# A change to a kernel

A Trainium2 kernel in raw Bass. Each change is traced through the code before it is run; then its result is given, and at the end why.

## The inputs

From the reference program:

~~~python
D_MODEL = 1024
BATCH = 1
SEQ = 512
DEPTH = 1
CHUNK = 64
CONV_W = D_MODEL
CONV_A_K = 3
LRU_W = D_MODEL
LRU_HEADS = 8
LRU_BW = LRU_W // LRU_HEADS
CONV_B_K = 4
LRU_C = 8.0
D_FF = 4 * D_MODEL
N_MOD = 6
N_IN = 3 * CONV_W + 2 * LRU_W + 2 * D_MODEL
EPS = 1e-6
SPLITS = (CONV_W, 2 * CONV_W, 3 * CONV_W, 3 * CONV_W + LRU_W,
          3 * CONV_W + 2 * LRU_W, 3 * CONV_W + 2 * LRU_W + D_MODEL)
kernel_name = "hybrid_shortconv_rglru_sandwich_adaln"
_drawn_inputs = setup_inputs
def setup_inputs(seed: int = 0) -> dict:
    key = jax.random.key(seed)
    ks = jax.random.split(key, 24)
    L, D = DEPTH, D_MODEL
    f32 = jnp.float32
    def nrm(k, shape, scale):
        return jax.random.normal(k, shape, f32) * scale
    u = jax.random.uniform(ks[15], (L, LRU_W), f32, 0.9, 0.999)
    return {
        "x": nrm(ks[0], (BATCH, SEQ, D), 1.0),
        "c": nrm(ks[1], (BATCH, D), 1.0),
        "w_mod": nrm(ks[2], (L, D, N_MOD * D), 0.5 * D ** -0.5),
        "b_mod": nrm(ks[3], (L, N_MOD * D), 0.02),
        "g_pre_mix": 1.0 + nrm(ks[4], (L, D), 0.02),
        "g_post_mix": 1.0 + nrm(ks[5], (L, D), 0.02),
        "w_in": nrm(ks[6], (L, D, N_IN), D ** -0.5),
        "conv_a_w": nrm(ks[7], (L, CONV_A_K, CONV_W), CONV_A_K ** -0.5),
        "conv_a_b": nrm(ks[8], (L, CONV_W), 0.02),
        "w_a_out": nrm(ks[9], (L, CONV_W, D), CONV_W ** -0.5),
        "conv_b_w": nrm(ks[10], (L, CONV_B_K, LRU_W), CONV_B_K ** -0.5),
        "conv_b_b": nrm(ks[11], (L, LRU_W), 0.02),
        "w_gate_r": nrm(ks[12], (L, LRU_HEADS, LRU_BW, LRU_BW), LRU_BW ** -0.5),
        "b_gate_r": nrm(ks[13], (L, LRU_W), 0.02),
        "w_gate_i": nrm(ks[14], (L, LRU_HEADS, LRU_BW, LRU_BW), LRU_BW ** -0.5),
        "b_gate_i": nrm(ks[16], (L, LRU_W), 0.02),
        "lru_lambda": jnp.log(u) - jnp.log1p(-u),
        "w_b_out": nrm(ks[17], (L, LRU_W, D), LRU_W ** -0.5),
        "w_o": nrm(ks[18], (L, D, D), D ** -0.5),
        "g_pre_mlp": 1.0 + nrm(ks[19], (L, D), 0.02),
        "g_post_mlp": 1.0 + nrm(ks[20], (L, D), 0.02),
        "w_mlp_up": nrm(ks[21], (L, D, D_FF), D ** -0.5),
        "w_mlp_down": nrm(ks[22], (L, D_FF, D), D_FF ** -0.5),
    }
def setup_inputs(seed=0):
    import zlib
    import numpy as np
    out = dict(_drawn_inputs(seed))
    spreads = {}
    factors = {'g_pre_mix': 5.911,
     'g_post_mix': 8.0,
     'conv_a_b': 64.0,
     'conv_b_b': 64.0,
     'b_gate_r': 200.0,
     'b_gate_i': 200.0,
     'g_pre_mlp': 28.139,
     'g_post_mlp': 104.964}
    for name, (base, spread) in spreads.items():
        noise = np.random.default_rng([zlib.crc32(name.encode()), seed]).standard_normal(out[name].shape)
        drawn = base * np.exp(spread * noise) if base else spread * noise
        out[name] = __import__('jax').numpy.asarray(drawn.astype(out[name].dtype))
    for name, factor in factors.items():
        out[name] = (out[name] * factor).astype(out[name].dtype)
    return out
~~~

## The kernel

This version passes the check below. Parts that the changes do not touch are left out, as marked.

~~~python
import concourse.bass as bass
from concourse import mybir
from contextlib import ExitStack
def hybrid_layer_kernel(nc, x, c, w_mod, b_mod, g_pre_mix, g_post_mix, w_in, conv_a_w, conv_a_b,
                        w_a_out, conv_b_w, conv_b_b, w_gate_r, b_gate_r, w_gate_i, b_gate_i,
                        lru_lambda, w_b_out, w_o, g_pre_mlp, g_post_mlp, w_mlp_up, w_mlp_down, out):
    f32 = mybir.dt.float32
    f32r = mybir.dt.float32r
    ALU = mybir.AluOpType
    ACT = mybir.ActivationFunctionType
    AX = mybir.AxisListType
    ds = bass.ds
    P = 128
    SEQ, D = x.shape[1], x.shape[2]
    NB = D // P
    TB = SEQ // P
    FB = w_mlp_up.shape[2] // P
    HALF = D // 2
# ... lines 19 to 30 left out
    PRODUCTS, SPLITS = 7, 4
    KHALF = FB // 2
    GROUP = 4
    DGROUPS = KHALF // GROUP
    CHUNKS = 2 * DGROUPS
# ... lines 36 to 42 left out
    w_sums = nc.dram_tensor("w_dn_sums", (4, CHUNKS, P, 2, HALF), f32, kind="Internal").ap()
    x_v = x[0].rearrange("(t p) d -> p t d", p=P)
    out_v = out[0].rearrange("(t p) d -> p t d", p=P)
    COL_B, COL_C, COL_V, COL_XB, COL_G, COL_UA, COL_UB = [j * D for j in range(7)]
    ctx = ExitStack()
    with ctx:
        def sem(name):
            return ctx.enter_context(nc.semaphore(name))
# ... lines 51 to 62 left out
        stat = sb("stat", [P, 16])
        eps_t = sb("eps_t", [P, 1])
        ysum = sb("ysum", [P, 3 * TB])
        zsum = sb("zsum", [P, 3 * TB])
        KIB = 1024
# ... lines 68 to 73 left out
        O_XS, O_HT, O_YA, O_YB, O_RING, O_RAW, O_HM, O_MB, O_MR, O_GS = [
# ... lines 75 to 77 left out
        xs = at("xs", [P, TB, D], O_XS)
# ... lines 79 to 81 left out
        wo2_hi = at("wo2_hi", [P, RING, D], O_HT, f32r)
        wo2_lo = at("wo2_lo", [P, RING, D], O_HT + 16 * KIB, f32r)
# ... lines 84 to 92 left out
        w_hi = at("w_hi", [P, RING, D], O_RING, f32r)
        w_lo = at("w_lo", [P, RING, D], O_RING + 16 * KIB, f32r)
        raw = at("raw", [P, RING, D], O_RAW)
        xnt = at("xnt", [P, NB, SEQ], O_HM)
        hm = at("hm", [P, NB, SEQ], O_HM)
        modb = at("modb", [P, 4 * D], O_MB)
        modb_lo = at("modb_lo", [P, 4 * D], O_MB, f32r)
        modb_hi = at("modb_hi", [P, HALF], O_XS + (NB - 1) * ROW, f32r)
        modb_hi_last = at("modb_hi_last", [P, HALF], O_HT, f32r)
        modraw = at("modraw", [P, 2, 2, HALF], O_MR)
        g_bc = at("g_bc", [P, 2, D], O_MR)
        gel = at("gel", [P, SEQ], O_GS)
        sig_a = at("sig_a", [P, SEQ], O_GS + ROW)
        picked = at("picked", [P, HALF // P, P], O_GS)[:, :, :]
        M0_BUFS = 14
        mod0_raw = [at(f"mod0_raw{b}", [P, 2, 2 * P], off) for b, off in
                    enumerate([O_YB + 2 * KIB * b for b in range(12)] + [O_MR + 2 * KIB * b for b in range(2)])]
        mod0 = at("mod0", [P, 2, D], O_YB + 24 * KIB)
# ... lines 111 to 117 left out
        xc, xc_hi, xc_lo, c_sb, ca, r_t, i_t, t_t, a_t, q_t = [
            at(nm, [P, SEQ], O_YB + ROW * k, f32r if nm in ("xc_hi", "xc_lo") else f32)
            for k, nm in enumerate("xc xc_hi xc_lo c_sb ca r_t i_t t_t a_t q_t".split())]
# ... lines 121 to 125 left out
        y1 = at("y1", [P, D], O_HM)
        xn2 = at("xn2", [P, D], O_HM + 4 * KIB)
        junk = at("junk", [P, D], O_HM + 12 * KIB)
        junk0 = at("junk0", [P, D], O_GS)
# ... lines 130 to 132 left out
        tx_hi = [at(f"tx_hi{i}", [P, NB // 2, TOK], off, f32r)
                 for i, off in enumerate((O_HM, O_HM + 4 * KIB, O_MB, O_MB + 8 * KIB))]
        tx_lo = [at(f"tx_lo{i}", [P, NB // 2, TOK], off, f32r)
                 for i, off in enumerate((O_HM + 8 * KIB, O_HM + 12 * KIB, O_MB + 4 * KIB, O_MR))]
        wop_hi = at("wop_hi", [P, PRODUCTS, QUAD], O_RING, f32r)
        wop_lo = at("wop_lo", [P, PRODUCTS, QUAD], O_RING + 16 * KIB, f32r)
# ... lines 139 to 152 left out
        hd_hi = at("hd_hi", [P, 2, GROUP, TOK], O_HM, f32r)
        hd_lo = at("hd_lo", [P, 2, GROUP, TOK], O_HM + 8 * KIB, f32r)
        raw_y = at("raw_y", [P, CHUNKS, D], O_YB)
        d_p1 = at("d_p1", [P, 2, HALF], O_MB)
        d_u2 = at("d_u2", [P, 2, HALF], O_MB + 4 * KIB)
        d_p5 = at("d_p5", [P, 2, HALF], O_MB + 8 * KIB)
        y2 = at("y2", [P, 2, D], O_MR)
        junk2 = at("junk2", [P, D], O_GS)
        ps = ctx.enter_context(nc.psum_tensor("ps", [P, 8, HALF], f32))
        B_R, B_I, B_T0, B_T1 = 4, 5, 6, 7
        C_GX, C_BS, C_BC, NEARLY = 0, NB, 2 * NB, 3 * NB
        C_GM, C_AB, C_BB, C_BR, C_BI, C_LAM, C_AW = [NEARLY + i * NB for i in range(7)]
        C_BW = C_AW + KA * NB
        NCOL = C_BW + KB * NB
        early = [(C_GX, g_pre_mix[0].rearrange("(b p) -> b p", p=P)),
                 (C_BS, b_mod[0, 0:2 * D].rearrange("(b p) -> b p", p=P))]
# ... lines 169 to 242 left out
        unit_done = sem("unit_done")
# ... lines 244 to 283 left out
        gm_ready = sem("gm_ready")
# ... lines 285 to 289 left out
        y_sq = sem("y_sq")
        y_sqrt = sem("y_sqrt")
        y_gained = sem("y_gained")
        y_rstd = sem("y_rstd")
# ... lines 294 to 313 left out
        prod_done = sem("prod_done")
# ... lines 315 to 323 left out
        d_copied = sem("d_copied")
        d_summed = sem("d_summed")
        hd_hi_ready = sem("hd_hi_ready")
        hd_lo_ready = sem("hd_lo_ready")
        z_out = sem("z_out")
# ... lines 329 to 338 left out
        def wo_count(k):
            return split_count(U_WO) + WO_ORDER.index(k)
# ... lines 341 to 359 left out
        def wait(eng, semaphore, count):
            if not isinstance(count, int) or count > 0:
                eng.wait_ge(semaphore, count)
        def mm3(dst, l_hi, l_lo, r_hi, r_lo, first, last, chained=False):
            nc.tensor.matmul(dst, l_hi, r_hi, start=first, stop=False, skip_group_check=chained)
            nc.tensor.matmul(dst, l_hi, r_lo, start=False, stop=False, skip_group_check=chained)
            return nc.tensor.matmul(dst, l_lo, r_hi, start=False, stop=last, skip_group_check=chained)
        OP_A11, OP_A12, OP_S2, OP_S1, OP_S3, OP_S4, OP_A22 = range(PRODUCTS)
        AFTER_P1, AFTER_P2, AFTER_P6, AFTER_P5, AFTER_P7, AFTER_P3, AFTER_P4 = range(1, PRODUCTS + 1)
        R1 = (4, 7)
# ... lines 370 to 378 stand in the diff
        down_raw = [raw[:, j, :] for j in range(RING)] + [raw_y[:, j, :] for j in RAW_Y]
        down_raw_in = raw_in + rows_in[0:CHUNKS]
        def rows_before(b):
            return 16 * len(range(b, NB * len(GROUPS), M0_BUFS))
        def chunk_count(i):
            turn, slot = divmod(i, RAW_SLOTS)
            return 16 * turn + (raw_count(U_DOWN) if slot < RING else rows_before(slot - RING) + 16)
        def w_dn_part(upper, right, c):
            k = KHALF * upper + 2 * c
            return w_dn_v[:, k:k + 2, right * HALF:(right + 1) * HALF]
        DOWN_PART = {D_A11: (0, 0), D_A12: (1, 0), D_A22: (1, 1)}
        def chunk_rows(i):
            p, c = divmod(i, CHUNKS)
            return w_sums[SUMS.index(p), c] if p in SUMS else w_dn_part(*DOWN_PART[p], c)
        def lane_count(l, n, step):
            return 16 * (2 * n - 1 + step + (l == 0))
        def sum_pieces():
            first = {D_S1: (0, 1), D_S3: (0, 0)}
            added = {D_S1: (1, 1), D_S2: (0, 0), D_S4: (1, 0), D_S3: (0, 1)}
            before = {D_S2: D_S1, D_S4: D_S2}
            for p in SUMS:
                for c in range(CHUNKS):
                    start = w_dn_part(*first[p], c) if p in first else w_sums[SUMS.index(before[p]), c]
                    yield w_sums[SUMS.index(p), c], start, w_dn_part(*added[p], c)
        def hid_part(upper, late, g):
            k = KHALF * upper + GROUP * g
            return hid[:, k:k + GROUP, late * TOK:(late + 1) * TOK]
        HD_PART = {D_A11: (0, 0), D_A12: (1, 0), D_S1: (0, 0), D_S2: (0, 0), D_S3: (0, 1), D_A22: (0, 0), D_S4: (1, 1)}
        HSUM_ORDER = (D_S1, D_S3, D_S2, D_A22)
        def wait_down(eng, p, tb):
            if tb == 0:
                eng.wait_ge(prod_done, PRODUCTS * NPAIR + p + 1)
            else:
                eng.wait_ge(unit_done, U_DOWN + CHUNKS * (p + 1))
        def hsum_count(p, g):
            return 4 + DGROUPS * HSUM_ORDER.index(p) + g + 1
        def copied_count(p, tb):
            return 2 * (D_A11, D_S1, D_S2).index(p) + tb + 1
        def summed_count(p, tb):
            return 2 * (D_S3, D_A12, D_S4).index(p) + tb + 1
        SUMMED_WITH = {D_S3: D_S1, D_A12: D_A11, D_S4: D_S2}
# ... lines 420 to 427 left out
        def load_vectors(eng, some, rows, base, semaphore):
            for off, vec in some:
                eng.dma_start(rows[off - base:off - base + vec.shape[0], :], vec).then_inc(semaphore, 16)
        block = ctx.enter_context(nc.Block())
        @block.sync
        def _(sp_eng):
            def load_unit(u, slot, src):
                wait(sp_eng, w_lo_ready, split_count(u - RING))
                sp_eng.sem_inc(loads_begun, 1)
                dst = raw[:, slot, :]
                if len(src.shape) == 3:
                    dst = dst.rearrange("p (k n) -> p k n", k=NB)
                sp_eng.dma_start(dst, src).then_inc(raw_in[slot], 16)
            def load_gates(n):
                wait(sp_eng, g_lo_ready, n)
                sp_eng.dma_start(graw[:, 0, :], w_gate_r[0, ds(n, 1)].rearrange("a p j -> p (a j)")).then_inc(graw_in, 16)
                sp_eng.dma_start(graw[:, 1, :], w_gate_i[0, ds(n, 1)].rearrange("a p j -> p (a j)")).then_inc(graw_in, 16)
            def load_mod0(g, m):
                r = NB * g + m
                if r >= M0_BUFS:
                    g0, m0 = divmod(r - M0_BUFS, NB)
                    if g0 == 0 and m0 < PE_ROWS:
                        sp_eng.wait_ge(mod0_rows, m0 + 1)
                    else:
                        sp_eng.wait_ge(mod0_acc, acc_count(g0, m0))
                k0 = GROUPS[g][0]
                src = w_mod_v[:, m, 0:2 * D].rearrange("p (a n) -> p a n", a=2)
                sp_eng.dma_start(mod0_raw[r % M0_BUFS][:, :, :], src[:, :, k0 * P:(k0 + 2) * P]).then_inc(rows_in[r % M0_BUFS], 16)
            def load_first_units(k):
                src = w_in_v[:, k, COL_C:COL_C + 3 * D].rearrange("p (j n) -> p j n", j=3)
                sp_eng.dma_start(raw0[:, k, :].rearrange("p (j n) -> p j n", j=3),
                                 src[:, :, 0:2 * P]).then_inc(raw0_in[k], 16)
            for t in range(TB):
                sp_eng.dma_start(xs[:, t, :], x_v[:, t, :]).then_inc(xr_in[t], 16)
# ... lines 462 to 464 left out
            load_vectors(sp_eng, vectors, vrows, NEARLY, vec_in)
# ... lines 466 to 473 left out
            sp_eng.dma_start(raw0b[:, :, :], w_in_v[:, :, COL_B:COL_B + 2 * P]).then_inc(raw0b_in, 16)
            def load_mix(n):
                for j, col in enumerate((COL_XB, COL_C, COL_V, COL_B)):
# ... lines 477 to 480 left out
            sp_eng.wait_ge(mod0_acc, acc_count(len(GROUPS) - 1, NB - 1))
            load_gates(0)
            load_gates(1)
            with sp_eng.Fori(3, NB) as n:
# ... lines 485 to 488 left out
            for j, (view, col) in enumerate(gate_cols):
                load_unit(U_GATE + j, j, view[:, :, ds(col, P)])
            def mod_and_next(n, nxt, nxt_cols):
                for j, (view, col) in enumerate(nxt_cols):
                    wait(sp_eng, mod_acc, 8 * n + 2 * j - 2)
                    sp_eng.sem_inc(loads_begun, 1)
                    sp_eng.dma_start(modraw[:, j % 2, :, :],
                                     w_mod_v[:, 2 * j:2 * j + 2, ds(2 * D + n * HALF, HALF)]).then_inc(modraw_in[j % 2], 16)
                    load_unit(U_GATE + 4 * n + 4 + j, j, view[:, :, ds(col + nxt * P, P)])
            mod_and_next(0, 1, gate_cols)
            with sp_eng.Fori(1, NB - 1) as n:
# ... lines 500 to 503 left out
            sp_eng.wait_ge(mod_acc, 8 * NB)
            sp_eng.dma_start(g_bc[:, 0, :], g_post_mix[0:1, :].to_broadcast([P, D])).then_inc(gbc_in, 16)
            sp_eng.dma_start(g_bc[:, 1, :], g_post_mlp[0:1, :].to_broadcast([P, D])).then_inc(gbc_in, 16)
            for k in range(NB):
                if k >= RING:
                    sp_eng.wait_ge(w_lo_ready, wo_count(k - RING))
                load_unit(U_WO + k, k % RING, w_o_v[:, k, :])
            sp_eng.wait_ge(m_f32, NB)
            for t in range(TB):
                sp_eng.dma_start(xs[:, t, :], x_v[:, t, :]).then_inc(xr_in[t], 16)
            for j in range(NCONV):
                load_unit(U_UP + j, j, w_up_v[:, :, j * P:(j + 1) * P])
            def load_pair(n, b):
                if isinstance(n, int) and n < 2:
                    sp_eng.wait_ge(w_lo_ready, split_count(U_UP + 2 * b + 1))
                else:
                    sp_eng.wait_ge(wop_lo_ready, SPLITS * (n - 1))
                sp_eng.sem_inc(loads_begun, 1)
                lower, upper = slice(0, NB // 2), slice(NB // 2, NB)
                f1, f2 = NCONV * P + 2 * n * P, NCONV * P + 2 * n * P + P
                for i, (ks, col) in enumerate(((lower, f2), (upper, f2), (lower, f1), (upper, f1))):
                    sp_eng.dma_start(up_raw[:, b, i, :].rearrange("p (k n) -> p k n", k=NB // 2),
# ... lines 526 to 528 left out
            with sp_eng.Fori(1, NPAIR // 2) as q:
                load_pair(2 * q, 0)
                load_pair(2 * q + 1, 1)
            def load_chunk(i):
                if i >= RAW_SLOTS:
                    sp_eng.wait_ge(w_lo_ready, split_count(U_DOWN + i - RAW_SLOTS))
                slot = i % RAW_SLOTS
                sp_eng.dma_start(down_raw[slot].rearrange("p (k n) -> p k n", k=2), chunk_rows(i)).then_inc(down_raw_in[slot], 16)
            for j in range(RING):
                sp_eng.wait_ge(wop_lo_ready, SPLITS * (NPAIR - 1 + j // 2))
                sp_eng.sem_inc(loads_begun, 1)
                load_chunk(j)
            load_chunk(RING)
            load_chunk(RING + 1)
            for j, product in enumerate((AFTER_P1, AFTER_P2, AFTER_P3)):
                sp_eng.wait_ge(prod_done, PRODUCTS * (NPAIR - 1) + product)
                load_chunk(RING + 2 + 2 * j)
                load_chunk(RING + 3 + 2 * j)
            for i in range(RAW_SLOTS, CHUNKS * PRODUCTS):
                p, c = divmod(i, CHUNKS)
                if p in SUMS and c == 0:
# ... lines 550 to 558 stand in the diff
        @block.gpsimd
        def _(pool):
            nc.gpsimd.memset(ident[:, :], 0.0).then_inc(const_ready, 1)
            pool.wait_ge(const_ready, 1)
            nc.gpsimd.affine_select(out=ident[:, :], in_=ident[:, :], compare_op=ALU.not_equal, fill=1.0,
                                    base=0, pattern=[[-1, P]], channel_multiplier=1).then_inc(const_ready, 1)
            nc.gpsimd.memset(ones[:, :], 1.0).then_inc(const_ready, 1)
            nc.gpsimd.memset(eps_t[:, :], EPS).then_inc(const_ready, 1)
            def first_units_lo(k):
                pool.wait_ge(w0_hi_ready, k + 1)
# ... lines 569 to 586 left out
            for i in range(4):
                pool.wait_ge(unit_done, 4 * NB // 2 + 4 * i)
                nc.gpsimd.memset(modb[:, i * D:(i + 1) * D], 0.0).then_inc(zeromb_ready, 1)
            pool.wait_ge(zeromb_ready, 4)
            pool.dma_start(modb[0:1, :], b_mod[0:1, 2 * D:6 * D]).then_inc(pool_in0, 16)
# ... lines 592 to 602 left out
        def _(act):
            A = nc.scalar.activation
            def split_hi(u, slot, u_free=None):
                if u_free is None:
                    u_free = 0 if isinstance(u, int) and u < N_FIRST + RING else u - RING + 1
                wait(act, unit_done, u_free)
# ... lines 609 to 613 left out
            A(ysum[:, 3 * TB - 1:3 * TB], eps_t[:, 0:1], ACT.Sigmoid)
            act.wait_ge(c_sum, 1)
            A(c_act[:, :], ps[:, B_T0, 0:NB], ACT.Sigmoid).then_inc(sig_c, 1)
            A(ysum[:, 3 * TB - 2:3 * TB - 1], eps_t[:, 0:1], ACT.Sqrt)
            for t in range(TB):
                act.wait_ge(xr_in[t], 16)
                wait(act, x_sq, t)
                A(junk0[:, :], xs[:, t, :], ACT.Square, accum_out=stat[:, t:t + 1]).then_inc(x_sq, 1)
                act.wait_ge(x_sq, t + 1)
                A(stat[:, 4 + t:5 + t], stat[:, t:t + 1], ACT.Sqrt, scale=1.0 / D, bias=eps_t[:, 0:1]).then_inc(x_sqrt, 1)
# ... lines 624 to 628 left out
            def modulate(k, g):
                act.wait_ge(col0_ready, col0_count(g))
                A(xnt[:, k, :], ps[:, k, :] if g == 0 else xnt[:, k, :], ACT.Identity, scale=s_mix[:, k:k + 1],
                  bias=mcol[:, k:k + 1]).then_inc(h_f32, 1)
# ... lines 633 to 662 left out
            def recurrence(n):
                act.wait_ge(gates_done, n + 1)
                bank_r, bank_i = gate_banks(n)
                A(r_t[:, :], ps[:, bank_r, :], ACT.Sigmoid, bias=cols[:, ds(C_BR + n, 1)]).then_inc(r_ready, 1)
                A(i_t[:, :], ps[:, bank_i, :], ACT.Sigmoid, bias=cols[:, ds(C_BI + n, 1)]).then_inc(i_ready, 1)
                act.wait_ge(r_ready, n + 1)
                A(t_t[:, :], r_t[:, :], ACT.Tanh, scale=k_pos[:, ds(n, 1)]).then_inc(t_ready, 1)
                A(a_t[:, :], r_t[:, :], ACT.Exp, scale=k_neg[:, ds(n, 1)]).then_inc(a_ready, 1)
                act.wait_ge(a_ready, n + 1)
                A(q_t[:, :], a_t[:, :], ACT.Square).then_inc(q_ready, 1)
            def recurrence_root(n):
                act.wait_ge(q2_ready, n + 1)
                A(q_t[:, :], q_t[:, :], ACT.Sqrt).then_inc(mult_ready, 1)
            def mix(n, after_xb, splits):
                xb_bank = bank(n, 0)
                act.wait_ge(unit_done, done(n, 0))
# ... lines 679 to 681 left out
                A(xc[:, :], ps[:, xb_bank, :], ACT.Identity, scale=cols[:, ds(C_BW + (KB - 1) * NB + n, 1)],
                  bias=cols[:, ds(C_BB + n, 1)]).then_inc(xc_tap, 1)
                first = isinstance(n, int)
                if first:
                    act.wait_ge(unit_done, done(n, 1))
# ... lines 687 to 695 left out
                if not first:
                    act.wait_ge(unit_done, 4 * n + 2)
# ... lines 698 to 703 left out
                A(ca[:, :], cvp[:, KA - 1:], ACT.Identity, scale=cols[:, ds(C_AW + (KA - 1) * NB + n, 1)],
                  bias=cols[:, ds(C_AB + n, 1)]).then_inc(ca_tap, 1)
# ... lines 706 to 721 left out
            def mod_hi(n, hi):
                A(hi[:, :], modb[:, ds(n * HALF, HALF)], ACT.Copy).then_inc(mod_hi_ready, 1)
            def mod_columns(n):
                A(modb[:, ds(n * HALF, HALF)], ps[:, B_T0, :], ACT.Copy).then_inc(mod_copied, 1)
            def gate(n):
                later = not isinstance(n, int)
                act.wait_ge(unit_done, U_GATE + 4 * n + 1)
# ... lines 729 to 735 left out
                act.wait_ge(unit_done, U_GATE + 4 * n + 2)
# ... lines 737 to 742 left out
                act.wait_ge(unit_done, U_GATE + 4 * n + 4)
# ... lines 744 to 758 left out
            def w_o_hi(k):
                j = k % RING
                if k >= RING:
                    act.wait_ge(unit_done, U_BOUT + k + 1)
# ... lines 763 to 774 left out
            def y_squares(t):
                if t < TB - 1:
                    act.wait_ge(y_done, t + 1)
                else:
                    act.wait_ge(unit_done, U_UP)
                for h in range(2):
                    A(junk[:, h * HALF:(h + 1) * HALF], ps[:, 2 * (t % 2) + h, :], ACT.Square,
                      accum_out=ysum[:, 2 * t + h:2 * t + h + 1]).then_inc(y_sq, 1)
                    if h == 0:
                        act.wait_ge(y_sq, 3 * t + 1)
                        A(ysum[:, 2 * TB + t:2 * TB + t + 1], ysum[:, 2 * t:2 * t + 1], ACT.Identity, scale=1.0 / D,
                          bias=eps_t[:, 0:1]).then_inc(y_sq, 1)
                act.wait_ge(y_sq, 3 * t + 3)
                A(stat[:, 12:13], ysum[:, 2 * t + 1:2 * t + 2], ACT.Sqrt, scale=1.0 / D,
                  bias=ysum[:, 2 * TB + t:2 * TB + t + 1]).then_inc(y_sqrt, 1)
            def up_split_hi(j):
                split_hi(U_UP + j, j, U_WO + j + 1)
            for t in range(TB):
# ... lines 793 to 798 left out
                A(junk[:, :], xs[:, t, :], ACT.Square, accum_out=stat[:, t:t + 1]).then_inc(x1_sq, 1)
                act.wait_ge(x1_sq, t + 1)
                A(stat[:, 13:14], stat[:, t:t + 1], ACT.Sqrt, scale=1.0 / D, bias=eps_t[:, 0:1]).then_inc(x1_sqrt, 1)
# ... lines 802 to 806 left out
                if t == 2:
                    act.wait_ge(gm_ready, 2)
                act.wait_ge(xn2_tr, t + 1)
                for k in range(NB // 2):
                    A(h2f[t // 2][:, k, t % 2 * P:(t % 2 + 1) * P], ps[:, B_R + 2 * (t % 2), k * P:(k + 1) * P], ACT.Identity,
                      scale=s_mlp[:, k:k + 1], bias=mcol[:, NB + k:NB + k + 1]).then_inc(h2_f32, 1)
                for part, semaphore in enumerate((h2_f32, h2_f32_dve)):
                    act.wait_ge(semaphore, NB // 2 * (t + 1))
# ... lines 815 to 817 left out
            def conv_hidden(j):
                act.wait_ge(unit_done, U_UP + j + 1)
# ... lines 820 to 822 left out
                A(hid[:, j, :], relu_t[:, j % 2, :], ACT.Square).then_inc(hid_ready, 1)
            def tx_split_hi(i, count):
                act.wait_ge(tx_f32, count)
# ... lines 826 to 837 left out
            def hidden_f1(n):
# ... lines 839 to 841 left out
                A(hid[:, ds(NCONV + 2 * n, 1), :], cf[:, 0:1, :], ACT.Square).then_inc(hid_ready, 1)
            def hidden_hi(a):
                p, g = divmod(a, DGROUPS)
                if a == 0:
                    act.wait_ge(prod_done, PRODUCTS * (NPAIR - 1) + AFTER_P6)
                elif a == 1:
                    act.wait_ge(prod_done, PRODUCTS * (NPAIR - 1) + AFTER_P5)
                else:
                    act.wait_ge(unit_done, U_DOWN + 2 * a - 2)
# ... lines 851 to 853 left out
                else:
                    act.wait_ge(hid_ready, KHALF * upper + GROUP * (g + 1))
                A(hd_hi[:, a % 2, :, :], hid_part(upper, late, g), ACT.Copy).then_inc(hd_hi_ready, 1)
            def down_hi(i):
                if i < RING:
                    act.wait_ge(prod_done, PRODUCTS * (NPAIR - 1) + (AFTER_P2, AFTER_P5, AFTER_P3, AFTER_P4)[i])
                else:
                    act.wait_ge(unit_done, U_DOWN + i - RING + 1)
                act.wait_ge(down_raw_in[i % RAW_SLOTS], chunk_count(i))
                A(w_hi[:, i % RING, :], down_raw[i % RAW_SLOTS], ACT.Copy).then_inc(w_hi_ready, 1)
            def down_copy(dst, p, tb):
                wait_down(act, p, tb)
                A(dst[:, tb, :], ps[:, D_BANK[p] + tb, :], ACT.Copy).then_inc(d_copied, 1)
            def hidden_f2_relu(n, b):
                act.wait_ge(prod_done, PRODUCTS * n + AFTER_P4)
                wait(act, hid_ready, NCONV + 2 * n)
                A(cf[:, 1, 0:TOK], ps[:, R1[b], 0:TOK], ACT.Relu, scale=-1.0).then_inc(cf2_relu, 1)
                act.wait_ge(c22_ready, n + 1)
                A(cf[:, 1, TOK:SEQ], c22_sb[:, :], ACT.Relu, scale=-1.0).then_inc(cf2_relu, 1)
            def hidden_f2(n):
                act.wait_ge(cf2_relu, 2 * n + 2)
                A(hid[:, ds(NCONV + 2 * n + 1, 1), :], cf[:, 1:2, :], ACT.Square).then_inc(hid_ready, 1)
            def pair(n, b, more):
                first = isinstance(n, int) and n == 0
                wait(act, prod_done, PRODUCTS * n)
                if first:
                    act.wait_ge(unit_done, U_UP + NCONV)
# ... lines 881 to 883 left out
                act.wait_ge(prod_done, PRODUCTS * n + AFTER_P1)
# ... lines 885 to 888 left out
                if more:
                    act.wait_ge(prod_done, PRODUCTS * n + AFTER_P2)
                    op_hi_a1(n + 1, 1 - b)
                act.wait_ge(prod_done, PRODUCTS * n + AFTER_P6)
# ... lines 893 to 896 left out
                act.wait_ge(prod_done, PRODUCTS * n + AFTER_P5)
# ... lines 898 to 906 left out
                if more:
                    act.wait_ge(prod_done, PRODUCTS * n + AFTER_P3)
# ... lines 909 to 916 left out
            conv_hidden(1)
            op_hi_s21(0)
            tx_split_hi(TX3, 2)
            conv_hidden(2)
            tx_split_hi(TX4, 4)
            op_hi_s34(0)
            conv_hidden(3)
            over_pairs(act, pair)
            down_hi(2)
            hidden_f2_relu(NPAIR - 1, 1)
# ... lines 927 to 932 stand in the diff
                if a == DGROUPS * D_S3:
                    down_copy(d_u2, D_S2, 0)
                down_hi(2 * a + 1)
                if a == DGROUPS * D_S3:
                    down_copy(d_u2, D_S2, 1)
                if a == DGROUPS * D_A12 + 2:
                    for tb in range(2):
                        down_copy(d_p1, D_A11, tb)
                    act.wait_ge(gm_ready, 2)
                    A(modb[:, 3 * D + HALF:4 * D], modb[:, 3 * D + HALF:4 * D], ACT.Identity, scale=-1.0).then_inc(gm_ready, 1)
# ... lines 943 to 972 stand in the diff
            def f(t):
                return t.bitcast(f32)
            def split_lo(u, slot):
                dve.wait_ge(w_hi_ready, split_count(u))
                V.tensor_tensor(w_lo[:, slot, :], raw[:, slot, :], f(w_hi[:, slot, :]), ALU.subtract).then_inc(w_lo_ready, 1)
            dve.wait_ge(sig_c, 1)
            V.tensor_tensor(c_act[:, :], c_act[:, :], ps[:, B_T0, 0:NB], ALU.mult).then_inc(cact, 1)
            dve.wait_ge(cact, 1)
            def softplus_step(i):
                if i == 0:
# ... lines 983 to 988 left out
                elif i == 2:
                    ins = V.tensor_tensor(sp[:, 2, :], sp[:, 1, :], sp[:, 3, :], ALU.mult)
                elif i == 3:
                    ins = V.tensor_tensor(sp[:, 3, :], sp[:, 2, :], sp[:, 2, :], ALU.mult)
                elif i == 4:
                    ins = V.tensor_scalar(sp[:, 4, :], sp[:, 3, :], 1.0 / 17, None, ALU.mult)
                elif 5 <= i < 12:
                    ins = V.scalar_tensor_tensor(sp[:, 4, :], sp[:, 4, :], 1.0 / (25 - 2 * i), sp[:, 3, :], ALU.add, ALU.mult)
                elif i == 12:
                    ins = V.scalar_tensor_tensor(sp[:, 4, :], sp[:, 4, :], 1.0, sp[:, 2, :], ALU.add, ALU.mult)
                elif i == 13:
                    ins = V.tensor_scalar(sp[:, 5, :], cols[:, C_LAM:C_LAM + NB], -LRU_C, 0.0, ALU.mult, ALU.max)
                elif i == 14:
                    ins = V.scalar_tensor_tensor(k_pos[:, :], sp[:, 4, :], 2.0 * LRU_C, sp[:, 5, :], ALU.mult, ALU.add)
                elif i == 15:
# ... lines 1004 to 1030 left out
            for t in range(TB):
                dve.wait_ge(x_sqrt, t + 1)
                V.reciprocal(stat[:, 8 + t:9 + t], stat[:, 4 + t:5 + t]).then_inc(x_rstd, 1)
                dve.wait_ge(x_rstd, t + 1)
                V.tensor_scalar(xs[:, t, :], xs[:, t, :], stat[:, 8 + t:9 + t], None, ALU.mult).then_inc(x_norm, 1)
# ... lines 1036 to 1059 left out
            def diagonal_product(src, count):
                wait(dve, diag_step, 2 * count)
                V.tensor_tensor(picked, src.rearrange("p (b j) -> p b j", j=P),
                                ident[:, None, :].to_broadcast([P, HALF // P, P]), ALU.mult).then_inc(diag_step, 1)
            def diagonal_sum(dst, count):
                dve.wait_ge(diag_step, 2 * count + 1)
# ... lines 1066 to 1077 left out
            def mix(n, after_conv, splits):
                first = isinstance(n, int)
                if first:
                    dve.wait_ge(unit_done, done(n, 2))
# ... lines 1082 to 1095 left out
                if not first:
                    dve.wait_ge(unit_done, 4 * n + 3)
# ... lines 1098 to 1111 left out
                dve.wait_ge(unit_done, done(n, 3))
# ... lines 1113 to 1128 left out
            def mod_lo(n, hi):
                dve.wait_ge(mod_hi_ready, n + 1)
                V.tensor_tensor(modb_lo[:, ds(n * HALF, HALF)], modb[:, ds(n * HALF, HALF)], f(hi[:, :]),
                                ALU.subtract).then_inc(mod_lo_ready, 1)
            def gate(n, after_g):
                def mod_chunk(j):
                    dve.wait_ge(modraw_in[j % 2], 16 * (2 * n + j // 2 + 1))
                    for a in range(2):
                        wait(dve, mod_acc, 8 * n + 2 * j + a)
                        V.scalar_tensor_tensor(modb[:, ds(n * HALF, HALF)], modraw[:, j % 2, a, :],
                                               c_act[:, 2 * j + a:2 * j + a + 1], modb[:, ds(n * HALF, HALF)],
# ... lines 1140 to 1151 left out
                dve.wait_ge(unit_done, U_GATE + 4 * n + 3)
# ... lines 1153 to 1166 left out
            for n in range(NB):
                dve.wait_ge(unit_done, U_BOUT + n + 1)
                dve.wait_ge(sigb_ready, n + 1)
                V.tensor_tensor(sig_b[:, n, :], sig_b[:, n, :], ps[:, n % RING, :], ALU.mult).then_inc(bout_scaled, 1)
                if n < RING:
                    dve.wait_ge(mod_copied, 6)
                    diagonal_product(modb[:, D + n * HALF:D + (n + 1) * HALF], n)
# ... lines 1174 to 1179 left out
                elif n == RING:
                    dve.wait_ge(gbc_in, 32)
                    dve.wait_ge(mod_copied, 8)
                    V.tensor_tensor(modb[:, 0:D], modb[:, 0:D], g_bc[:, 0, :], ALU.mult).then_inc(gm_ready, 1)
# ... lines 1184 to 1203 left out
            dve.wait_ge(gm_ready, 1)
            V.tensor_tensor(modb[:, 3 * D:4 * D], modb[:, 3 * D:4 * D], g_bc[:, 1, :], ALU.mult).then_inc(gm_ready, 1)
            dve.wait_ge(m_lo_ready, NB)
            for t in range(TB):
                for h in range(2):
                    dve.wait_ge(y_sq, 3 * t + 2 * h + 1)
                    V.tensor_tensor(y1[:, h * HALF:(h + 1) * HALF], ps[:, 2 * (t % 2) + h, :],
                                    modb[:, h * HALF:(h + 1) * HALF], ALU.mult).then_inc(y_gained, 1)
                dve.wait_ge(y_sqrt, t + 1)
                V.reciprocal(stat[:, 14:15], stat[:, 12:13]).then_inc(y_rstd, 1)
                dve.wait_ge(y_rstd, t + 1)
                dve.wait_ge(y_gained, 2 * t + 2)
                dve.wait_ge(xr_in[t], 32)
                V.scalar_tensor_tensor(xs[:, t, :], y1[:, :], stat[:, 14:15], xs[:, t, :], ALU.mult, ALU.add).then_inc(x1_ready, 1)
# ... lines 1218 to 1222 left out
                V.reciprocal(stat[:, 15:16], stat[:, 13:14]).then_inc(x1_rstd, 1)
                dve.wait_ge(x1_rstd, t + 1)
                wait(dve, xn2_tr, t)
                V.tensor_scalar(xn2[:, :], xs[:, t, :], stat[:, 15:16], None, ALU.mult).then_inc(xn2_ready, 1)
# ... lines 1227 to 1246 left out
            def tx_split_lo(i, count):
                dve.wait_ge(tx_hi_ready, count)
# ... lines 1249 to 1266 left out
            def pair(n, b, more):
# ... lines 1268 to 1275 left out
                dve.wait_ge(prod_done, PRODUCTS * n + AFTER_P2)
# ... lines 1277 to 1283 left out
                dve.wait_ge(prod_done, PRODUCTS * n + AFTER_P7)
# ... lines 1285 to 1289 left out
                else:
                    split_lo_down(0)
                    hidden_lo(0)
                dve.wait_ge(prod_done, PRODUCTS * n + AFTER_P3)
                dve.wait_ge(u2_copied, n + 1)
                V.tensor_tensor(cf[:, 0, TOK:SEQ], u2_sb[:, :], ps[:, R2[b], 0:TOK], ALU.add).then_inc(c12_ready, 1)
            def split_lo_down(i):
                dve.wait_ge(w_hi_ready, split_count(U_DOWN + i))
                V.tensor_tensor(w_lo[:, i % RING, :], down_raw[i % RAW_SLOTS], f(w_hi[:, i % RING, :]), ALU.subtract).then_inc(w_lo_ready, 1)
            def hidden_lo(a):
                p, g = divmod(a, DGROUPS)
                dve.wait_ge(hd_hi_ready, a + 1)
                V.tensor_tensor(hd_lo[:, a % 2, :, :], hid_part(*HD_PART[p], g), f(hd_hi[:, a % 2, :, :]),
                                ALU.subtract).then_inc(hd_lo_ready, 1)
            def hidden_sum(p, g):
                dve.wait_ge(hid_ready, KHALF * (p > 0) + GROUP * (g + 1))
                q11, q12, q21, q22 = [hid_part(upper, late, g) for upper in range(2) for late in range(2)]
                if p == D_A11:
                    ins = V.tensor_tensor(q11, q11, q12, ALU.subtract)
                elif p == D_A12:
                    dve.wait_ge(tx_f32, hsum_count(D_S1, g))
                    ins = V.tensor_tensor(q12, q22, q12, ALU.subtract)
                elif p == D_S1:
                    ins = V.scalar_tensor_tensor(q11, q11, -1.0, q22, ALU.mult, ALU.subtract)
                else:
                    ins = V.scalar_tensor_tensor(q11, q11, -1.0, q21, ALU.mult, ALU.subtract)
                ins.then_inc(tx_f32, 1)
# ... lines 1317 to 1327 left out
            tx_split_lo(TX3, 3)
            tx_split_lo(TX4, 4)
            over_pairs(dve, pair)
            split_lo_down(1)
            hidden_lo(1)
            hidden_sum(D_A11, 0)
            split_lo_down(2)
            split_lo_down(3)
            hidden_sum(D_A11, 1)
            def down_add(dst, p, tb):
# ... lines 1338 to 1386 stand in the diff
                pe.wait_ge(w_lo_ready, split_count(u))
                for k in range(NB):
                    last = mm3(ps[:, bank, :], w_hi[:, slot, k * P:(k + 1) * P], w_lo[:, slot, k * P:(k + 1) * P],
                               r_hi[:, k, :], r_lo[:, k, :], k == 0, k == NB - 1)
                last.then_inc(unit_done, 1)
            pe.wait_ge(c_in, 16)
            pe.wait_ge(const_ready, 2)
            nc.tensor.transpose(ps[:, B_T0, 0:NB], crows[:, :], ident[0:NB, 0:NB]).then_inc(c_sum, 1)
            def unread(count, dst):
                for _ in range(count):
# ... lines 1397 to 1445 left out
            for k in range(NB):
                pe.wait_ge(w0_lo_ready, k + 1)
                pe.wait_ge(h_lo, k + 1)
                for i, (j, col, n) in enumerate(FIRST_UNITS):
# ... lines 1450 to 1460 left out
                    if k == NB - 1:
                        last.then_inc(unit_done, 1)
# ... lines 1463 to 1515 left out
            def mod_columns(n, hi):
# ... lines 1517 to 1519 left out
                nc.tensor.matmul(ps[:, B_T0, :], ones[:, :].bitcast(f32r), modb_lo[:, ds(n * HALF, HALF)], start=False, stop=True).then_inc(mod_sum, 1)
# ... lines 1521 to 1524 left out
            for j, bank_sem in enumerate((gelu_ready, siga_ready, m_part, sigb_ready)):
# ... lines 1526 to 1543 left out
            for t in range(TB):
# ... lines 1545 to 1549 left out
                for k in order:
# ... lines 1551 to 1554 left out
                    for h in range(2):
                        cs = slice(h * HALF, (h + 1) * HALF)
                        last = mm3(ps[:, 2 * (t % 2) + h, :], m_hi[:, k, t * P:(t + 1) * P], m_lo[:, k, t * P:(t + 1) * P],
                                   wh[:, k % RING, cs], wl[:, k % RING, cs], k == order[0], k == order[-1])
                    if t == TB - 1:
                        last.then_inc(unit_done, 1)
# ... lines 1561 to 1564 left out
            def up_first(j, half, halfway=lambda: None):
# ... lines 1566 to 1576 left out
                if half == 1:
                    last.then_inc(unit_done, 1)
# ... lines 1579 to 1585 left out
            def product(op, x_hi, x_lo, bank, opens, closes):
# ... lines 1587 to 1590 left out
                last.then_inc(prod_done, 1)
# ... lines 1592 to 1622 left out
            over_pairs(pe, pair)
            def down(a, tb, ks):
                p, g = divmod(a, DGROUPS)
                for k in ks:
                    i = 2 * a + k // 2
                    if k % 2 == 0:
                        pe.wait_ge(w_lo_ready, split_count(U_DOWN + i))
                    cs = slice(k % 2 * HALF, (k % 2 + 1) * HALF)
                    mm = mm3(ps[:, D_BANK[p] + tb, :], hd_hi[:, a % 2, k, tb * P:(tb + 1) * P],
                             hd_lo[:, a % 2, k, tb * P:(tb + 1) * P], w_hi[:, i % RING, cs], w_lo[:, i % RING, cs],
# ... lines 1633 to 1642 stand in the diff
                if a == DGROUPS * D_S1:
                    pe.wait_ge(c11_ready, NPAIR - 1)
# ... lines 1645 to 1662 stand in the diff
_OUTS = [((1, 512, 1024), 'float32')]
def kernel(**inputs):
    import numpy as _np
    import concourse.bacc as _bacc
    from concourse import mybir as _mybir
    from concourse.bass_utils import run_bass_kernel_spmd as _run
    nc = _bacc.Bacc("TRN2", target_bir_lowering=False, num_devices=1)
    arrays, args = {}, []
    for name in _INS:
        a = _np.ascontiguousarray(inputs[name])
        arrays[f"in_{name}_dram"] = a
        args.append(nc.dram_tensor(f"in_{name}_dram", a.shape, _mybir.dt.from_np(a.dtype), kind="ExternalInput").ap())
    for i, (shape, dtype) in enumerate(_OUTS):
# ... lines 1676 to 1680 left out
~~~

## The check

Each version is built for the chip and then run in the instruction-level simulator with its race detector on. The run must end, and the outputs must be finite and agree with the reference within bounds. A version can fail by a data race, a semaphore race, a deadlock, NaN or inf, wrong values, a read of memory that it has not written, or a refusal by the build. The simulator fills memory that was never written with NaN and refuses most reads of bytes that still belong to an earlier tile.

## Change 1, to the kernel above

~~~diff
--- before.py
+++ after.py
@@ -370,9 +370,11 @@
         R2 = (5, 0)
         R3 = (6, 1)
         TX2, TX1, TX3, TX4 = range(4)
-        D_A11, D_A12, D_S1, D_S2, D_S3, D_A22, D_S4 = range(PRODUCTS)
+        D_A11, D_A12, D_S1, D_S2, D_S3, D_S4, D_A22 = range(PRODUCTS)
         DR1, DR3, DR2 = 2, 4, 6
-        D_BANK = (DR1, DR3, DR2, DR1, DR1, DR1, DR2)
+        D_BANK = (DR1, DR3, DR2, DR1, DR1, DR2, DR1)
+        D_END = DGROUPS * D_A22
+        Z_ORDER = (2, 3, 0, 1)
         SUMS = (D_S1, D_S2, D_S3, D_S4)
         RAW_SLOTS = RING + CHUNKS
         RAW_Y = (2, 6, 0, 4, 1, 5, 3, 7)
@@ -550,9 +552,9 @@
                     for l in range(2):
                         sp_eng.wait_ge(pool_in[l], lane_count(l, (SUMS.index(p) + 1) * CHUNKS // 2, 1))
                 load_chunk(i)
-            for t in range(TB):
+            for i, t in enumerate(Z_ORDER):
                 for h in range(2):
-                    sp_eng.wait_ge(z_out, 2 * t + h + 1)
+                    sp_eng.wait_ge(z_out, 2 * i + h + 1)
                     sp_eng.dma_start(out_v[:, t, h * HALF:(h + 1) * HALF],
                                      xs[:, t, h * HALF:(h + 1) * HALF]).then_inc(out_done, 16)
             sp_eng.wait_ge(out_done, 16 * 2 * TB)
@@ -927,6 +929,19 @@
             down_hi(3)
             hidden_f1(NPAIR - 1)
             hidden_f2(NPAIR - 1)
+            def z_square(t, h, src):
+                A(junk2[:, h * HALF:(h + 1) * HALF], src, ACT.Square,
+                  accum_out=zsum[:, 2 * t + h:2 * t + h + 1]).then_inc(y_sq, 1)
+            def z_first(t, h, src, count):
+                z_square(t, h, src)
+                act.wait_ge(y_sq, 3 * TB + count)
+                A(zsum[:, 2 * TB + t:2 * TB + t + 1], zsum[:, 2 * t + h:2 * t + h + 1], ACT.Identity, scale=1.0 / D,
+                  bias=eps_t[:, 0:1]).then_inc(y_sq, 1)
+            def z_second(t, h, src, count):
+                z_square(t, h, src)
+                act.wait_ge(y_sq, 3 * TB + count)
+                A(stat[:, 12 + t:13 + t], zsum[:, 2 * t + h:2 * t + h + 1], ACT.Sqrt, scale=1.0 / D,
+                  bias=zsum[:, 2 * TB + t:2 * TB + t + 1]).then_inc(y_sqrt, 1)
             for a in range(2, DGROUPS * PRODUCTS):
                 hidden_hi(a)
                 down_hi(2 * a)
@@ -943,30 +958,21 @@
                 if a == DGROUPS * D_S2 + 2:
                     for tb in range(2):
                         down_copy(d_p5, D_S1, tb)
-            def z_square(t, h, src):
-                A(junk2[:, h * HALF:(h + 1) * HALF], src, ACT.Square,
-                  accum_out=zsum[:, 2 * t + h:2 * t + h + 1]).then_inc(y_sq, 1)
-            def z_first(t, h, src, count):
-                z_square(t, h, src)
-                act.wait_ge(y_sq, 3 * TB + count)
-                A(zsum[:, 2 * TB + t:2 * TB + t + 1], zsum[:, 2 * t + h:2 * t + h + 1], ACT.Identity, scale=1.0 / D,
-                  bias=eps_t[:, 0:1]).then_inc(y_sq, 1)
-            def z_second(t, h, src, count):
-                z_square(t, h, src)
-                act.wait_ge(y_sq, 3 * TB + count)
-                A(stat[:, 12 + t:13 + t], zsum[:, 2 * t + h:2 * t + h + 1], ACT.Sqrt, scale=1.0 / D,
-                  bias=zsum[:, 2 * TB + t:2 * TB + t + 1]).then_inc(y_sqrt, 1)
+                if a == DGROUPS * D_S4 + 2:
+                    for t in range(2, TB):
+                        act.wait_ge(d_summed, summed_count(D_S3, t - 2))
+                        z_first(t, 1, d_p5[:, t - 2, :], 2 * (t - 2) + 1)
+                if a == D_END + 1:
+                    for t in range(2, TB):
+                        act.wait_ge(d_summed, summed_count(D_S4, t - 2))
+                        z_second(t, 0, d_u2[:, t - 2, :], 4 + t - 1)
+                if a == D_END + 2:
+                    for t in range(2):
+                        act.wait_ge(d_summed, summed_count(D_A12, t))
+                        z_first(t, 0, d_p1[:, t, :], 6 + 2 * t + 1)
             for t in range(2):
-                act.wait_ge(d_summed, summed_count(D_A12, t))
-                z_first(t, 0, d_p1[:, t, :], 3 * t + 1)
                 wait_down(act, D_A22, t)
-                z_second(t, 1, ps[:, DR1 + t, :], 3 * t + 3)
-            for t in range(2, TB):
-                act.wait_ge(d_summed, summed_count(D_S3, t - 2))
-                z_first(t, 1, d_p5[:, t - 2, :], 6 + 2 * (t - 2) + 1)
-            for t in range(2, TB):
-                act.wait_ge(d_summed, summed_count(D_S4, t - 2))
-                z_second(t, 0, d_u2[:, t - 2, :], 10 + t - 1)
+                z_second(t, 1, ps[:, DR1 + t, :], 10 + t + 1)
         @block.vector
         def _(dve):
             V = nc.vector
@@ -1338,49 +1344,50 @@
                 wait_down(dve, p, tb)
                 dve.wait_ge(d_copied, copied_count(SUMMED_WITH[p], tb))
                 V.tensor_tensor(dst[:, tb, :], dst[:, tb, :], ps[:, D_BANK[p] + tb, :], ALU.add).then_inc(d_summed, 1)
-            for a in range(2, DGROUPS * PRODUCTS):
-                p, g = divmod(a, DGROUPS)
-                hidden_lo(a)
-                split_lo_down(2 * a)
-                if a == DGROUPS * D_A22:
-                    down_add(d_p5, D_S3, 0)
-                split_lo_down(2 * a + 1)
-                if a == DGROUPS * D_A22:
-                    down_add(d_p5, D_S3, 1)
-                if p <= D_S2:
-                    hidden_sum(p, g)
-                if a == DGROUPS * D_A22 + 2:
-                    for tb in range(2):
-                        down_add(d_p1, D_A12, tb)
             def z_gain(t, h, src):
                 cs = slice(h * HALF, (h + 1) * HALF)
                 V.tensor_tensor(y2[:, t % 2, cs], src, modb[:, 3 * D + h * HALF:3 * D + (h + 1) * HALF],
                                 ALU.mult).then_inc(y_gained, 1)
             def z_rows(t, gained):
-                dve.wait_ge(y_sqrt, TB + t + 1)
+                dve.wait_ge(y_sqrt, TB + Z_ORDER.index(t) + 1)
                 V.reciprocal(stat[:, t:t + 1], stat[:, 12 + t:13 + t]).then_inc(y_rstd, 1)
-                dve.wait_ge(y_rstd, TB + t + 1)
+                dve.wait_ge(y_rstd, TB + Z_ORDER.index(t) + 1)
                 dve.wait_ge(y_gained, 2 * TB + gained)
                 for h in range(2):
                     cs = slice(h * HALF, (h + 1) * HALF)
                     V.scalar_tensor_tensor(xs[:, t, cs], y2[:, t % 2, cs], stat[:, t:t + 1], xs[:, t, cs],
                                            ALU.mult, ALU.add).then_inc(z_out, 1)
-            dve.wait_ge(gm_ready, 3)
+            for a in range(2, DGROUPS * PRODUCTS):
+                p, g = divmod(a, DGROUPS)
+                hidden_lo(a)
+                split_lo_down(2 * a)
+                split_lo_down(2 * a + 1)
+                if p <= D_S2:
+                    hidden_sum(p, g)
+                if a == DGROUPS * D_S4 + 1:
+                    for tb in range(2):
+                        down_add(d_p5, D_S3, tb)
+                if a == DGROUPS * D_S4 + 2:
+                    for tb in range(2):
+                        down_add(d_p1, D_A12, tb)
+                if a == D_END + 1:
+                    for tb in range(2):
+                        down_add(d_u2, D_S4, tb)
+                    dve.wait_ge(gm_ready, 3)
+                if D_END + 1 <= a < D_END + 3:
+                    t = a - D_END + 1
+                    dve.wait_ge(d_summed, summed_count(D_S4, t - 2))
+                    z_gain(t, 1, d_p5[:, t - 2, :])
+                    z_gain(t, 0, d_u2[:, t - 2, :])
+            for t in range(2, TB):
+                z_rows(t, 2 * (t - 1))
             for t in range(2):
-                dve.wait_ge(d_summed, summed_count(D_A12, t))
+                dve.wait_ge(z_out, 2 * t + 2)
                 z_gain(t, 0, d_p1[:, t, :])
-                dve.wait_ge(y_sq, 3 * TB + 3 * t + 3)
+            for t in range(2):
+                dve.wait_ge(y_sq, 3 * TB + 10 + t + 1)
                 z_gain(t, 1, ps[:, DR1 + t, :])
-                z_rows(t, 2 * t + 2)
-            for t in range(2, TB):
-                dve.wait_ge(d_summed, summed_count(D_S3, t - 2))
-                dve.wait_ge(z_out, 2 * (t - 2) + 2)
-                z_gain(t, 1, d_p5[:, t - 2, :])
-            for t in range(2, TB):
-                down_add(d_u2, D_S4, t - 2)
-                dve.wait_ge(d_summed, summed_count(D_S4, t - 2))
-                z_gain(t, 0, d_u2[:, t - 2, :])
-                z_rows(t, t + 5)
+                z_rows(t, 7 + t)
         @block.tensor
         def _(pe):
             def column_unit(u, slot, r_hi, r_lo, bank):
@@ -1633,10 +1640,21 @@
                              p in (D_A11, D_A12, D_S1) and g + k == 0, g == DGROUPS - 1 and k == GROUP - 1, True)
                 return mm
             DOWN_AFTER = {D_S2: (d_copied, copied_count(D_A11, 0)), D_S3: (d_copied, copied_count(D_S2, 0)),
-                          D_A22: (d_summed, summed_count(D_S3, 0)), D_S4: (d_copied, copied_count(D_S1, 0))}
+                          D_S4: (d_copied, copied_count(D_S1, 0)), D_A22: (d_summed, summed_count(D_S3, 0))}
+            def down_block(a, tb):
+                p, g = divmod(a, DGROUPS)
+                if g == 0 and p in DOWN_AFTER:
+                    semaphore, count = DOWN_AFTER[p]
+                    pe.wait_ge(semaphore, count + tb)
+                if tb == 0:
+                    mm = down(a, tb, range(GROUP))
+                    if g == DGROUPS - 1:
+                        mm.then_inc(prod_done, 1)
+                else:
+                    down(a, tb, range(GROUP // 2)).then_inc(unit_done, 1)
+                    down(a, tb, range(GROUP // 2, GROUP)).then_inc(unit_done, 1)
             pe.wait_ge(relu_ready, NCONV)
-            for a in range(DGROUPS * PRODUCTS):
-                p, g = divmod(a, DGROUPS)
+            for a in range(D_END + DGROUPS - 2):
                 if a == DGROUPS * D_A12:
                     pe.wait_ge(cf2_relu, 2 * NPAIR - 3)
                     pe.wait_ge(c12_ready, NPAIR - 1)
@@ -1645,18 +1663,12 @@
                     pe.wait_ge(cf2_relu, 2 * NPAIR - 1)
                 pe.wait_ge(hd_lo_ready, a + 1)
                 for tb in range(2):
-                    if g == 0 and p in DOWN_AFTER:
-                        semaphore, count = DOWN_AFTER[p]
-                        pe.wait_ge(semaphore, count + tb)
+                    down_block(a, tb)
+            for tb in range(2):
+                for a in range(D_END + DGROUPS - 2, D_END + DGROUPS):
                     if tb == 0:
-                        mm = down(a, tb, range(GROUP))
-                    else:
-                        down(a, tb, range(GROUP // 2)).then_inc(unit_done, 1)
-                        mm = down(a, tb, range(GROUP // 2, GROUP))
-                    if g == DGROUPS - 1:
-                        mm.then_inc(unit_done if tb else prod_done, 1)
-                    elif tb == 1:
-                        mm.then_inc(unit_done, 1)
+                        pe.wait_ge(hd_lo_ready, a + 1)
+                    down_block(a, tb)
 _INS = ['x', 'c', 'w_mod', 'b_mod', 'g_pre_mix', 'g_post_mix', 'w_in', 'conv_a_w', 'conv_a_b',
         'w_a_out', 'conv_b_w', 'conv_b_b', 'w_gate_r', 'b_gate_r', 'w_gate_i', 'b_gate_i',
         'lru_lambda', 'w_b_out', 'w_o', 'g_pre_mlp', 'g_post_mlp', 'w_mlp_up', 'w_mlp_down']
~~~

### Trace

1. The diff, in order:
   - The product order becomes A11=0, A12=1, S1=2, S2=3, S3=4, S4=5, A22=6; `D_BANK` follows; `D_END`=24 and `Z_ORDER`=(2,3,0,1) are new.
   - SP stores rows in `Z_ORDER` against `z_out`.
   - ACT moves the z helpers above the loop and runs most squares inside it at a=22, 25 and 26 (`y_sq`, `y_sqrt`, `zsum`, `stat`, `junk2`).
   - DVE moves `down_add` to a=21, 22 and 25, two row gains to a=25 and 26, and row finishing to the tail (`d_summed`, `y_gained`, `y_rstd`, `y2`, `z_out`).
   - PE factors out `down_block` and reorders the last two groups as tb 0, then tb 1 (`prod_done`, `unit_done`, banks 2 and 3).

2. Constants: DGROUPS=4, CHUNKS=8, RING=4 (16 KiB of 4 KiB rows), RAW_SLOTS=12, TB=4. Does the renumbering change the arithmetic? Banks are A11, S2, S3, A22 in 2/3, A12 in 4/5, and S1, S4 in 6/7. Only A11, A12 and S1 open with `start`, so S2, S3, A22 add onto A11 and S4 adds onto S1, as before. S4 and A22 use different banks, so their swap leaves both sums alone.

3. Operands for the new order. `HD_PART`, `DOWN_PART`, `SUMS` and `HSUM_ORDER` are keyed by name. S4 reads hid quadrant (1,1), which no `hidden_sum` writes. A22 reads (0,0) after the fourth sum, made by DVE at a=12..15 under `if p <= D_S2` (S2 is still 3). Lines 851 to 853, holding the tx_f32 branch, are left out. The order is covered anyway: ACT `hidden_hi(24)` waits for `unit_done` U_DOWN+46, which needs PE a=22, hence `hd_lo_ready` 23, which DVE gives after those sums. S4's weight chunks, i=40..47, wait for `pool_in` at `SUMS.index`=3, the full count; the pool's lines are left out.

4. PE increments. Each a adds two to `unit_done` in its tb 1 block, and `prod_done` rises at g=3, tb 0. The first loop runs a=0..25: unit_done U_DOWN+52. The tail runs (26,0), (27,0), (26,1), (27,1): prod_done reaches 7·NPAIR+7 after (27,0), and unit_done reaches U_DOWN+56. `wait_down(A22,0)` and `(A22,1)` ask exactly those.

5. Can the reordered tail have its weights or hidden tiles overwritten, or hang? Chunks 52..55 fill all four ring slots and a=26, 27 fill both hd slots. `down_hi(55)` needs U_DOWN+52 and `hidden_hi(27)` needs U_DOWN+52; both come from a=25, before the tail. Nothing loads after them. Closed. The special waits at D_A12, D_S1 and the like are below 26, so none is lost.

6. Bank ownership around the swap.
   - `copied_count`: A11 1,2; S1 3,4; S2 5,6; ACT copies at a=6, 14, 16 in that order. S4 at PE a=20 waits for 3+tb before writing 6/7.
   - `summed_count`: S3 1,2; A12 3,4; S4 5,6; DVE adds at a=21, 22, 25 in that order. A22 at PE a=24 waits for 1+tb before writing banks 2/3.
   - The Trainium skill's PSUM page says two engines in one bank and quadrant at once is an error, so each overlap matters. At DVE a=21 PE is on 6/7. At DVE a=25 the add reads 6/7 after unit_done U_DOWN+48, while PE is on 2/3. Banks 4/5 are idle at a=22.

7. Do these waits form a cycle? DVE a=21 waits for U_DOWN+40, PE a=19. PE a=24 needs d_summed 1, given at DVE a=21. ACT a=22 waits for d_summed 2 only after `down_hi(45)`; DVE needs only `down_hi(43)` to reach its add. ACT a=25 waits for d_summed 6 after `down_hi(51)`, which is all that DVE's `split_lo_down(51)` needs; DVE then needs PE a=23. `gm_ready` 3 comes at ACT a=6. No cycle.

8. `y_sq` starts at 12.
   - a=22: t=2 square 13, waits 12+1, identity 14; t=3 square 15, waits 12+3, identity 16.
   - a=25: counts 5 and 6, squares 17 and 18.
   - a=26: counts 7 and 9: 19, 20, 21, 22.
   - Tail: counts 11 and 12: 23 and 24.
   
   Every wait equals the count after its own square, and earlier identities are included, so each `zsum` read is ordered. Each reuse of a `junk2` half lies behind such a wait.

9. `y_sqrt` goes 5, 6, 7, 8 for t=2, 3, 0, 1, matching `TB + Z_ORDER.index(t) + 1`. `y_rstd` follows the same order. `stat[12+t]` and `stat[t]` are distinct columns; their former readers finished before the pairs.

10. `y_gained` starts at 8. a=25 gives 10 (t=2), a=26 gives 12 (t=3). `z_rows(2)` waits 8+2, `z_rows(3)` 8+4. Then t=0 and t=1 left halves give 14; t=0 right half gives 15, and `z_rows(0, 7)` waits 15; t=1 gives 16 and waits 16. All match.

11. Is a `y2` slot overwritten while read? t=2 and t=0 share slot 0, t=3 and t=1 slot 1. `z_gain(0,0)` waits for z_out 2, both halves of row 2; `z_gain(1,0)` waits for 4. The right halves come later in the same queue.

12. Does the earlier write of `y2` at O_MR hit a live tile? `tx_lo[3]` lies there, read by PE in the up products. DVE at a=25 has passed `down_add` of S4, whose unit_done wait follows all of those. `g_bc` was consumed before `gm_ready` 2. `junk2` at O_GS, first written at ACT a=22, likewise follows PE a=20 and DVE's pairs. The tiles of lines 139 to 152 are not printed. d_p5 and d_u2 reach the gains after d_summed 5 or 6, which also covers the S3 adds; modb's fourth row block lies above d_p5.

13. The final reads of PSUM: ACT squares bank 2 after prod_done while PE writes bank 3. DVE gains bank 2 only after y_sq 23, that very square, and bank 3 after 24. ACT on bank 3 beside DVE on bank 2 are separate banks.

14. Output: DVE raises z_out once per half in row order 2, 3, 0, 1; SP waits 2i+h+1 with i the position in `Z_ORDER`. Row 2 waits 1, 2; row 1 waits 7, 8. The closing `out_done` total is unchanged.

15. No printed line yields a fault. The riskiest new access is the split A22 tail, with ACT and DVE reading bank 2 while PE fills bank 3; `dve.wait_ge(y_sq, 3 * TB + 10 + t + 1)` and `wait_down(act, D_A22, t)` close it. The forecast is a pass, with residual doubt in the omitted branch and layout lines.

Verdict before the run: it passes the check (chance of passing: 88 in 100).

### Result

The version passed the check. It also gave the right result on a Trainium2 chip.

## Why change 1 passed

A near version deadlocked:

~~~text
DeadlockException: Deadlock detected!
simulate(): machine quiescent with 13 timeline(s) still parked — deadlock:
  Core 0: DVE waits for an instruction of its own.
  The program has branches, so an instruction said to be still to come may never run.
  Core 0: DVE is stuck at I-3224 (TensorTensor, kernel.py:1349): z_out (Sem254) is 0 and must be >= 2. DVE I-3233 (TensorScalarPtr, kernel.py:1358) would add 1, but comes 5 instructions after this wait, on the same engine; 3 more instructions would add to it.
[cut]
~~~

From that version to this one:

~~~diff
--- before.py
+++ after.py
@@ -959,13 +959,13 @@
                     for tb in range(2):
                         down_copy(d_p5, D_S1, tb)
-                if a == DGROUPS * D_S4 + 3:
+                if a == DGROUPS * D_S4 + 2:
                     for t in range(2, TB):
                         act.wait_ge(d_summed, summed_count(D_S3, t - 2))
                         z_first(t, 1, d_p5[:, t - 2, :], 2 * (t - 2) + 1)
-                if a == D_END + 3:
+                if a == D_END + 1:
                     for t in range(2, TB):
                         act.wait_ge(d_summed, summed_count(D_S4, t - 2))
                         z_second(t, 0, d_u2[:, t - 2, :], 4 + t - 1)
-                if a == D_END + 5:
+                if a == D_END + 2:
                     for t in range(2):
                         act.wait_ge(d_summed, summed_count(D_A12, t))
@@ -1362,25 +1362,24 @@
                 hidden_lo(a)
                 split_lo_down(2 * a)
-                if a == DGROUPS * D_S4:
-                    down_add(d_p5, D_S3, 0)
                 split_lo_down(2 * a + 1)
-                if a == DGROUPS * D_S4:
-                    down_add(d_p5, D_S3, 1)
                 if p <= D_S2:
                     hidden_sum(p, g)
+                if a == DGROUPS * D_S4 + 1:
+                    for tb in range(2):
+                        down_add(d_p5, D_S3, tb)
                 if a == DGROUPS * D_S4 + 2:
                     for tb in range(2):
                         down_add(d_p1, D_A12, tb)
-                if a == D_END + 2:
+                if a == D_END + 1:
                     for tb in range(2):
                         down_add(d_u2, D_S4, tb)
-                if D_END + 3 <= a < D_END + 5:
-                    t = a - D_END - 1
                     dve.wait_ge(gm_ready, 3)
+                if D_END + 1 <= a < D_END + 3:
+                    t = a - D_END + 1
                     dve.wait_ge(d_summed, summed_count(D_S4, t - 2))
                     z_gain(t, 1, d_p5[:, t - 2, :])
                     z_gain(t, 0, d_u2[:, t - 2, :])
-                if D_END + 5 <= a < D_END + 7:
-                    z_rows(a - D_END - 3, 2 * (a - D_END - 4))
+            for t in range(2, TB):
+                z_rows(t, 2 * (t - 1))
             for t in range(2):
                 dve.wait_ge(z_out, 2 * t + 2)
~~~

The easiest place to break is the gate on the tail's left halves, `dve.wait_ge(z_out, 2 * t + 2)`. It sits before the DVE's own later `z_rows`, and `z_out` is raised only inside `z_rows`. By the code, `for a in range(2, DGROUPS * PRODUCTS)` ends at a=27, with `D_END`=24.

Two lines keep it right. The gains run under `if D_END + 1 <= a < D_END + 3`, so a=25 and 26 give t=2 and 3. The rows then run in a separate loop, `for t in range(2, TB): z_rows(t, 2 * (t - 1))`, ahead of the gates. They raise `z_out` to 4 before the waits for 2 and 4.

The near version put those rows under `if D_END + 5 <= a < D_END + 7`, that is a=29 and 30, which the loop never reaches. So `z_out` stayed 0, as the message says ("is 0 and must be >= 2"). The increments left, one from I-3233 and 3 more, are the four of rows 0 and 1, behind the wait on the same engine.

Its ACT branch `if a == D_END + 5` was also dead. Its gains needed a=27 and 28, so row 3's never ran. By count ACT would stall in the tail, at `y_sq` 19 waiting for 23; the message as printed does not show that. The present ACT branches use a=22, 25 and 26.

The trace in hindsight. Steps 8 to 11 cover the counts at which the near version failed. Recounted: `y_gained` reaches 10, 12, 14, 15, 16 against waits for 10, 12, 15, 16, and `z_out` reaches 4 before the tail's waits for 2 and 4. Step 11 names both waits but does not say that `z_rows(2)` and `z_rows(3)` stand earlier on the same queue, outside the loop. Step 7, on cycles, leaves `z_out` out, and no step sets the added branches against the loop's last a=27. The passing trips 21, 22, 25 and 26 are all inside it. Step 3 on `tx_f32` and the pool, and step 12 on the unprinted tiles, rested partly on left-out lines; the simulator pass and the chip's right result settle these doubts for the tested inputs.

To carry over. When work moves into a loop under conditions such as `a == D_END + k`, check that each such trip lies inside the loop's range, and that, for every semaphore which only that engine raises and which it later waits on, enough increments stand earlier on its queue.
